# A change to a kernel

A Trainium2 kernel in Tile. Each change is traced through the code before it is run; then its result is given, and at the end why.

## The inputs

From the reference program:

~~~python
D_MODEL = 1024
BATCH = 1
SEQ = 256
DEPTH = 2
HEAD_DIM = 64
GLA_HEADS = 4
GLA_DK = 64
GLA_DV = 128
GLA_GATE_RANK = 16
GLA_GATE_NORM = 16.0
GLA_CHUNK = 64
MOBA_HEADS = 4
MOBA_BLOCK = 256
MOBA_TOPK = 3
MOBA_Q_CHUNK = 16
DSA_HEADS = 4
DSA_TOPK = 256
IDX_HEADS = 8
IDX_DIM = 64
DSA_Q_CHUNK = 64
ROPE_THETA = 500000.0
ROPE_FRACTION = 4
MIX_WIDTH = GLA_HEADS * GLA_DV + MOBA_HEADS * HEAD_DIM + DSA_HEADS * HEAD_DIM
N_EXPERTS = 16
N_GROUPS = 4
EXPERTS_PER_GROUP = N_EXPERTS // N_GROUPS
TOP_K = 2
D_FF = 512
DN_ALPHA = (2 * DEPTH) ** 0.25
DN_BETA = (8 * DEPTH) ** -0.25
LN_EPS = 1e-5
RMS_EPS = 1e-6
IN_WIDTHS = (
    GLA_HEADS * GLA_DK, GLA_HEADS * GLA_DK, GLA_HEADS * GLA_DV, GLA_GATE_RANK, GLA_HEADS * GLA_DV,
    MOBA_HEADS * HEAD_DIM, MOBA_HEADS * HEAD_DIM, MOBA_HEADS * HEAD_DIM,
    DSA_HEADS * HEAD_DIM, DSA_HEADS * HEAD_DIM, DSA_HEADS * HEAD_DIM,
    IDX_HEADS * IDX_DIM, IDX_DIM, IDX_HEADS,
)
IN_WIDTH = sum(IN_WIDTHS)
def setup_inputs(seed: int = 0) -> dict:
    key = jax.random.key(seed)
    ks = jax.random.split(key, 16)
    f32 = jnp.float32
    def normal(k, shape, scale):
        return jax.random.normal(k, shape, f32) * scale
    x = normal(ks[0], (BATCH, SEQ, D_MODEL), 1.0)
    offsets = jax.random.randint(ks[1], (BATCH, 1), 0, 4096, dtype=jnp.int32)
    positions = offsets + jnp.arange(SEQ, dtype=jnp.int32)[None, :]
    w_in = normal(ks[2], (DEPTH, D_MODEL, IN_WIDTH), D_MODEL ** -0.5)
    gla_gate_up = normal(ks[3], (DEPTH, GLA_GATE_RANK, GLA_HEADS * GLA_DK), GLA_GATE_RANK ** -0.5)
    gla_gate_bias = normal(ks[4], (DEPTH, GLA_HEADS * GLA_DK), 0.1)
    gla_norm_gain = 1.0 + normal(ks[5], (DEPTH, GLA_DV), 0.01)
    w_out = normal(ks[6], (DEPTH, MIX_WIDTH, D_MODEL), MIX_WIDTH ** -0.5 * DN_BETA)
    ln_mix_g = 1.0 + normal(ks[7], (DEPTH, D_MODEL), 0.01)
    ln_mix_b = normal(ks[8], (DEPTH, D_MODEL), 0.01)
    router_w = normal(ks[9], (D_MODEL, N_EXPERTS), D_MODEL ** -0.5)
    router_bias = normal(ks[10], (N_EXPERTS,), 0.01)
    w_expert_gate = normal(ks[11], (DEPTH, N_EXPERTS, D_MODEL, D_FF), D_MODEL ** -0.5)
    w_expert_up = normal(ks[12], (DEPTH, N_EXPERTS, D_MODEL, D_FF), D_MODEL ** -0.5)
    w_expert_down = normal(ks[13], (DEPTH, N_EXPERTS, D_FF, D_MODEL), D_FF ** -0.5 * DN_BETA)
    ln_ffn_g = 1.0 + normal(ks[14], (DEPTH, D_MODEL), 0.01)
    ln_ffn_b = normal(ks[15], (DEPTH, D_MODEL), 0.01)
    return {'x': x, 'positions': positions, 'w_in': w_in, 'gla_gate_up': gla_gate_up,
            'gla_gate_bias': gla_gate_bias, 'gla_norm_gain': gla_norm_gain, 'w_out': w_out,
            'ln_mix_g': ln_mix_g, 'ln_mix_b': ln_mix_b, 'router_w': router_w,
            'router_bias': router_bias, 'w_expert_gate': w_expert_gate,
            'w_expert_up': w_expert_up, 'w_expert_down': w_expert_down,
            'ln_ffn_g': ln_ffn_g, 'ln_ffn_b': ln_ffn_b}
def setup_inputs(seed=0):
    import zlib
    import numpy as np
    out = dict(_drawn_inputs(seed))
    spreads = {}
    factors = {'gla_norm_gain': 16.294}
    for name, (base, spread) in spreads.items():
        noise = np.random.default_rng([zlib.crc32(name.encode()), seed]).standard_normal(out[name].shape)
        drawn = base * np.exp(spread * noise) if base else spread * noise
        out[name] = __import__('jax').numpy.asarray(drawn.astype(out[name].dtype))
    for name, factor in factors.items():
        out[name] = (out[name] * factor).astype(out[name].dtype)
    return out
~~~

## The kernel

This version passes the check below. Parts that the changes do not touch are left out, as marked.

~~~python
import math
from contextlib import ExitStack
import concourse.bass as bass
import concourse.tile as tile
from concourse import mybir
from concourse._compat import with_exitstack
F32 = mybir.dt.float32
F32R = mybir.dt.float32r
BF = mybir.dt.bfloat16
I32 = mybir.dt.int32
AF = mybir.ActivationFunctionType
OP = mybir.AluOpType
AX = mybir.AxisListType
P = 128
D = 1024
KT = D // P
L = 256
NT = L // P
DEPTH = 2
IN_W = 3672
E = 16
FF = 512
CAP = 64
ALPHA = (2 * DEPTH) ** 0.25
LN_EPS = 1e-5
RMS_EPS = 1e-6
BIG = 1e30
SENT = -3e38
THETA = 500000.0
TWO_PI = 2.0 * math.pi
CHUNKS = {"I": ([(3088, 584)], (3, 3, 2), (292, 292)), "GV": ([(512, 528)], (3, 3, 2), (264, 264)),
          "GK": ([(0, 512)], (4, 4), (512,)), "S": ([(2320, 512)], (4, 4), (512,)),
          "V": ([(2064, 256), (2832, 256)], (4, 4), (512,)), "M": ([(1552, 512)], (4, 4), (512,)),
          "GG": ([(1040, 512)], (4, 4), (512,))}
ORDER = ("I", "M", "V", "GV", "S", "GK", "GG")
OUT_ORDER = (6, 4, 0, 2)
NFEED = 15
EXTRA = ((0, "g", 2, "44", 2), (1, "d", 1, "22", 6), (2, "u", 2, "22", 6), (0, "g", 3, "42", 9), (0, "u", 1, "44", 9),
         (0, "d", 3, "22", 9), (1, "u", 1, "22", 9))
N_T1 = 6
N_T2 = 18
N_T4 = 8
N_SM = 12
N_WS = 3
N_FIRST = 4
N_AHEAD = 4
LAG = 2000.0
TRIG = 8000.0
N_FILL = 2
N_LAST = 2
N_WARM = 8
N_WARM2 = 3
P_OVER = 6
N_P0 = 512
class Order:
    HOP = 100.0
    FAR = 170.0
    NEAR = {"PE": 0.0, "ACT": 0.0, "DVE": 125.0, "POOL": 100.0}
    SETS = {AF.Exp: 0, AF.Ln: 1, AF.Sigmoid: 2, AF.Silu: 3, AF.Sin: 4}
    def __init__(self, nc):
        self.nc = nc
        self.clk = {"PE": 0.0, "ACT": 0.0, "DVE": 0.0, "POOL": 0.0}
        self.ready = {}
        self.banks = [0.0] * 8
        self.held = {}
        self.tasks = []
        self.table = None
        self.pe = _Lane(self, nc.tensor, "PE")
        self.act = _Lane(self, nc.scalar, "ACT")
        self.dve = _Lane(self, nc.vector, "DVE")
        self.pool = _Lane(self, nc.gpsimd, "POOL")
    def when(self, aps):
        return max([self.ready[a.tensor.name][0] for a in aps if a.tensor.name in self.ready], default=0.0) + self.HOP
# ... lines 74 to 86 left out
    def mark(self, name, lane):
        self.ready[name] = (self.clk[lane], lane)
    def take(self, name):
        self.banks.remove(min(self.banks))
        self.held[name] = 0.0
    def free(self, *aps):
        for a in aps:
            self.banks.append(self.held.pop(a.tensor.name))
    def due(self, want):
        if want is None:
            return 0.0
        if isinstance(want, int):
            free = sorted(self.banks)
            return free[want - 1] + self.HOP if len(free) >= want else None
        if isinstance(want, float):
# ... lines 102 to 111 left out
    def spawn(self, gen):
        t = [gen, None]
        if self._step(t):
            self.tasks.append(t)
    def _step(self, t):
        try:
            t[1] = next(t[0])
            return True
        except StopIteration:
            return False
    def poll(self):
        moved = True
        while moved:
            moved = False
            for t in list(self.tasks):
                d = self.due(t[1])
                if d is not None and d <= self.clk["PE"]:
                    if not self._step(t):
                        self.tasks.remove(t)
                    moved = True
                    break
# ... lines 133 to 149 left out
    def __init__(self, order, eng, lane):
        self.o, self.e, self.lane = order, eng, lane
    def cost(self, name, out, ins, kw, scalars=0):
        def free(a):
            n = 1
            for s in a.shape[1:]:
                n *= s
            return n
# ... lines 158 to 196 left out
def trunk_kernel(ctx, tc, x, positions, w_in, gate_up, gate_bias, norm_gain, w_out, ln_mix_g, ln_mix_b,
                 router_w, router_bias, w_eg, w_eu, w_ed, ln_ffn_g, ln_ffn_b, out, manual=True, dbg=None):
    nc = tc.nc
    cp = ctx.enter_context(tc.tile_pool(name="cp", bufs=1))
    fp = ctx.enter_context(tc.tile_pool(name="fp", bufs=NFEED))
    wp = ctx.enter_context(tc.tile_pool(name="wp", bufs=1))
    pp = ctx.enter_context(tc.tile_pool(name="pp", bufs=8, space=bass.MemoryType.PSUM))
    ctx.enter_context(tc.manual_schedule())
    od = Order(nc)
    pe, act, dve, pool = od.pe, od.act, od.dve, od.pool
    def dram(a, off, *dims):
        return bass.AP(tensor=a.tensor, offset=a.offset + off, ap=[list(d) for d in dims])
    def bank(name="ps"):
        b = pp.tile([P, 512], F32, name=name, tag="ps")
        od.take(b.tensor.name)
        return b
    def t2(name, shape=(P, 512), dt=F32):
        return wp.tile(list(shape), dt, name=name, tag="t2", bufs=N_T2)
    def t4(name, shape, dt=F32):
        return wp.tile(list(shape), dt, name=name, tag="t4", bufs=N_T4)
    def t1(name, shape, dt=F32):
        return wp.tile(list(shape), dt, name=name, tag="t1", bufs=N_T1)
    def sm(name, n, dt=F32, parts=P):
        return wp.tile([parts, n], dt, name=name, tag="sm", bufs=N_SM)
    def hT4(name, dt):
        return t4(name, (P, 4, L), dt)
    specs = []
    def w_cols(arr, layer, rows, width, r0, nk, cols):
        o = 0
        res = []
        for c, n in cols:
            res.append(((slice(0, nk), slice(o, o + n)), dram(arr, layer * rows * width + r0 * P * width + c,
                                                              [width, P], [P * width, nk], [1, n])))
            o += n
        return res, nk, o
    def w_pair(arr, l, p, rows, width, r0, nk):
        res = []
        for i in range(2):
            res.append(((slice(i * nk, i * nk + nk), slice(0, width)),
                        dram(arr, (l * E + 2 * p + i) * rows * width + r0 * P * width,
                             [width, P], [P * width, nk], [1, width])))
        return res, 2 * nk, width
    for l in range(DEPTH):
        for key in ORDER:
            cols, groups, _ = CHUNKS[key]
            k0 = 0
            for i, nk in enumerate(groups):
                specs.append(((l, key, i), w_cols(w_in, l, D, IN_W, k0, nk, cols)))
                k0 += nk
        for k0 in OUT_ORDER:
            specs.append(((l, "O", k0), w_cols(w_out, l, D, D, k0, 2, [(0, D)])))
        for p in range(E // 2):
            for nm, arr in (("g", w_eg), ("u", w_eu)):
                for i in range(4):
                    specs.append(((l, nm, p, i), w_pair(arr, l, p, D, FF, 2 * i, 2)))
            for k in range(4):
                u = w_pair(w_ed, l, p, FF, D, k, 1)
                if (p, k) == (E // 2 - 1, 3):
                    u = [((slice(0, 2), slice(512 * n, 512 * n + 512)),
                          dram(w_ed, ((l * E + 2 * p) * FF + k * P) * D + 512 * n, [D, P], [FF * D, 2], [1, 512]))
                         for n in range(2)], 2, D
                specs.append(((l, "d", p, k), u))
    feed = {}
    issued = [0]
    extra = {(l, nm, p, i) for l in range(DEPTH) for p, nm, i, _, _ in EXTRA}
    known = dict(specs)
    def more_extra(l, step):
        for p, nm, i, where, when in EXTRA:
            if when == step:
                parts, nk, w = known[l, nm, p, i]
                ts = []
                for (_, src), tag in zip(parts, where):
                    if tag == "4":
                        t = t4("wx", (P, D))
                        nc.sync.dma_start(t.rearrange("p (a n) -> p a n", n=w), src)
                        ts += [t[:, 0:512], t[:, 512:1024]]
                    else:
                        for j in range(2):
                            ts.append(t2("wx"))
                            nc.sync.dma_start(ts[-1], src[:, j] if nk == 4 else src[:, 0, 512 * j:512 * j + 512])
                feed[l, nm, p, i] = ts
    def more(n=1):
        for _ in range(n):
            while issued[0] < len(specs) and specs[issued[0]][0] in extra:
                issued[0] += 1
            if issued[0] >= len(specs):
                return
            key, (parts, nk, w) = specs[issued[0]]
            issued[0] += 1
            t = fp.tile([P, nk, w], F32, name="wf", tag="wf")
            for (ks, cs), src in parts:
                nc.sync.dma_start(t[:, ks, cs], src)
            feed[key] = t
    def tap(name, ap):
        if dbg is not None and name in dbg:
            nc.sync.dma_start(dbg[name], ap)
    h = []
    for t in range(NT):
        z = t4("h", (P, D))
        for n in range(2):
            nc.sync.dma_start(z[:, 512 * n:512 * n + 512], dram(x, t * P * D + 512 * n, [D, P], [1, 512]))
        h.append(z)
        more(1)
        od.ready[z.tensor.name] = (3500.0 + 3900.0 * t, "SP")
        od.ready[feed[specs[t][0]].tensor.name] = (5900.0 + 3900.0 * t, "SP")
    def lnvec(arr, l, name):
        g = t4(name, (P, D))
        nc.gpsimd.dma_start(g[0:1], dram(arr, l * D, [D, 1], [1, D]))
        nc.gpsimd.partition_broadcast(g, g[0:1])
        return g
    posi = cp.tile([P, NT], I32, name="posi")
    nc.scalar.dma_start(posi, dram(positions, 0, [1, P], [P, NT]))
    lnr = t1("lnr", (6 * KT + DEPTH, P))
    rw = cp.tile([P, KT, E], F32, name="rw")
    rb = cp.tile([P, E], F32, name="rb")
    gup = cp.tile([17, 256], F32, name="gup")
    def gate_weights(l):
        nc.sync.dma_start(gup[0:16], dram(gate_up, l * 16 * 256, [256, 16], [1, 256]))
        nc.sync.dma_start(gup[16:17], dram(gate_bias, l * 256, [256, 1], [1, 256]))
    more(N_FIRST)
    for i, (arr, l) in enumerate(((ln_mix_g, 0), (ln_mix_b, 0), (ln_mix_g, 1), (ln_mix_b, 1),
                                  (ln_ffn_g, 0), (ln_ffn_b, 0))):
        nc.sync.dma_start(lnr[i * KT:(i + 1) * KT], dram(arr, l * D, [P, KT], [1, P]))
    nc.sync.dma_start(lnr[6 * KT:6 * KT + DEPTH], dram(norm_gain, 0, [P, DEPTH], [1, P]))
    nc.sync.dma_start(rw, dram(router_w, 0, [E, P], [P * E, KT], [1, E]))
    nc.sync.dma_start(rb, dram(router_bias, 0, [0, P], [1, E]))
    gate_weights(0)
    more(NFEED - 2 - N_FIRST)
    ones = cp.tile([P, P], F32, name="ones")
    nc.gpsimd.memset(ones, 1.0)
    ident = cp.tile([P, P], F32, name="ident")
    nc.gpsimd.affine_select(out=ident, in_=ones, pattern=[[-1, P]], compare_op=OP.is_equal, fill=0.0,
                            base=0, channel_multiplier=1)
    madd = cp.tile([P, L], F32, name="madd")
    nc.gpsimd.memset(madd, 0.0)
    nc.gpsimd.affine_select(out=madd[:, P:], in_=madd[:, P:], pattern=[[-1, P]], compare_op=OP.is_ge,
                            fill=-BIG, base=0, channel_multiplier=1)
    triu = cp.tile([P, P], F32, name="triu")
    nc.gpsimd.affine_select(out=triu, in_=ones, pattern=[[1, P]], compare_op=OP.is_ge, fill=0.0,
                            base=0, channel_multiplier=-1)
    nc.gpsimd.memset(triu[0:64, 64:128], 0.0)
    trium = cp.tile([P, P], I32, name="trium")
    nc.gpsimd.tensor_copy(trium, triu)
    strict = cp.tile([P, P], BF, name="strict")
    strf = t1("strf", (P, P))
    nc.gpsimd.affine_select(out=strf, in_=ones, pattern=[[1, P]], compare_op=OP.is_gt, fill=0.0,
                            base=0, channel_multiplier=-1)
    nc.gpsimd.tensor_copy(strict, strf)
    ones_b = cp.tile([P, P], BF, name="ones_b")
    nc.gpsimd.tensor_copy(ones_b, ones)
    iota = cp.tile([P, CAP], F32, name="iota")
    nc.gpsimd.iota(iota, pattern=[[1, CAP]], base=0, channel_multiplier=0, allow_small_or_imprecise_dtypes=True)
    pref = cp.tile([P, E], F32, name="pref")
    nc.gpsimd.iota(pref, pattern=[[-1, E]], base=E, channel_multiplier=0, allow_small_or_imprecise_dtypes=True)
    below = cp.tile([P, 4, 4], I32, name="below")
    bel = sm("bel", 16)
    nc.gpsimd.affine_select(out=bel.rearrange("p (a j) -> p a j", j=4), in_=ones[:, 0:16].rearrange("p (a j) -> p a j", j=4),
                            pattern=[[1, 4], [-1, 4]], compare_op=OP.is_gt, fill=0.0, base=0, channel_multiplier=0)
    nc.gpsimd.tensor_copy(below.rearrange("p a j -> p (a j)"), bel)
    mhalf = cp.tile([P, 8], F32, name="mhalf")
    nc.gpsimd.memset(mhalf, -0.5)
    rc = cp.tile([P, NT, 16], F32, name="rc")
    rs = cp.tile([P, NT, 2, 8], F32, name="rs")
    def trig_tables():
        def free():
            return od.clk["DVE"] <= od.clk["PE"] + 300
# ... lines 363 to 370 left out
        yield free
        turns = sm("turns", 16)
        dve.tensor_scalar(turns, ang[:, 0:16], 1.0 / TWO_PI, None, op0=OP.mult)
        turni = sm("turni", 16, I32)
        dve.tensor_copy(turni, turns)
        dve.tensor_copy(turns, turni)
        yield free
# ... lines 378 to 385 left out
        def wrapped(a, n):
            dve.tensor_scalar(wrap[:, 0:n], a, math.pi, -TWO_PI, op0=OP.is_gt, op1=OP.mult)
            dve.tensor_add(a, a, wrap[:, 0:n])
# ... lines 389 to 405 left out
    def mm(o, a, b, start=True, stop=True):
        pe.matmul(o, a, b, start=start, stop=stop, skip_group_check=True)
    def tr(o, i):
        pe.transpose(o, i, ident[:i.shape[0], :i.shape[0]])
    cols = cp.tile([P, 6 * KT + DEPTH], F32, name="cols")
    lnT = cols[:, 0:6 * KT].rearrange("p (l g k) -> p l g k", l=3, g=2)
    rwc = cp.tile([P, KT, 2 * E], F32, name="rwc")
    nc.gpsimd.memset(rwc, 0.0)
    fold = cp.tile([P, E], F32, name="fold")
# ... lines 415 to 419 left out
    rbe = cp.tile([P, E], F32, name="rbe")
# ... lines 421 to 434 left out
        b_ = bank("rw")
# ... lines 436 to 444 left out
    def rope(y, off, nh, t):
        v = y[:, off:off + nh * 64].rearrange("p (h d) -> p h d", d=64)
        sw = bass.AP(tensor=y.tensor, offset=y.offset + off + 8, ap=[y.ap[0], [64, nh], [-8, 2], [1, 8]])
        ra = wp.tile([P, 128], F32, name="ra", tag="rp", bufs=2)[:, 0:nh * 16].rearrange("p (h j) -> p h j", h=nh)
        rb_ = wp.tile([P, 128], F32, name="rb", tag="rp", bufs=2)[:, 0:nh * 16].rearrange("p (h j) -> p h j", h=nh)
        dve.tensor_mul(ra, v[:, :, 0:16], rc[:, t, None, :].to_broadcast([P, nh, 16]))
        dve.tensor_mul(rb_.rearrange("p h (a j) -> p h a j", a=2), sw,
                       rs[:, t, None, :, :].to_broadcast([P, nh, 2, 8]))
        dve.tensor_add(v[:, :, 0:16], ra, rb_)
    def warm(n):
        b_ = bank("warm")
        for i in range(n):
            mm(b_[:, 0:L], ident, madd)
        od.free(b_)
    def split(ps, hi, lo, eng=dve, scale=None):
        if scale is not None:
            act.activation(hi, ps, AF.Copy, scale=scale)
            eng.scalar_tensor_tensor(lo, ps, scale, hi.bitcast(F32), op0=OP.mult, op1=OP.subtract)
            return
        act.activation(hi, ps, AF.Copy)
        eng.tensor_sub(lo, ps, hi.bitcast(F32))
    class Pieces:
        def __init__(self, plan, ahead):
            self.plan, self.ahead, self.made, self.i, self.j = plan, ahead, {}, 0, 0
            self.left = {}
            for key, _, _, _ in plan:
                self.left[key] = self.left.get(key, 0) + 1
        def fill(self, eng=dve):
            while self.i < len(self.plan) and self.i < self.j + self.ahead:
# ... lines 474 to 485 left out
                self.i += 1
        def next(self):
            self.fill()
            r = self.made.pop(self.j)
            self.j += 1
            return r
    def ln_stats(mv, st):
        dve.bn_aggr(mv[:, 0:2], st)
        dve.tensor_scalar(mv[:, 2:3], mv[:, 1:2], LN_EPS, None, op0=OP.add)
        pool.tensor_tensor(mv[:, 3:4], mv[:, 2:3], mhalf[:, 0:1], op=OP.pow)
# ... lines 496 to 536 left out
        b_ = bank("pv")
# ... lines 538 to 553 left out
    def weight_pieces(l):
        plan = []
        for key in ORDER:
            _, groups, cols = CHUNKS[key]
            for i, nk in enumerate(groups):
                plan += [((l, key, i), kk, cols[0] * j, n) for kk in range(nk) for j, n in enumerate(cols)]
        for k0 in OUT_ORDER:
            plan += [((l, "O", k0), kk, 512 * n, 512) for kk in range(2) for n in range(2)]
        return Pieces(plan, N_WS)
    def halves(l):
        return [hT4("hhi", F32R) for _ in range(2)], [hT4("hlo", F32R) for _ in range(2)]
    def split_t(l, t, z, hhi, hlo, affine, halves=(0, 1)):
        for kk in halves:
# ... lines 567 to 601 left out
        def leave(t, c0, c1, q):
            q.dma_start(dram(out, t * P * D + c0, [D, P], [1, c1 - c0]), z[t][:, c0:c1])
# ... lines 604 to 624 left out
    for l in range(DEPTH):
        done = set()
        def project(widths, res, first):
            yield 2 * len(widths)
            ps = [[bank("pj") for _ in widths] for _ in range(NT)]
# ... lines 630 to 659 left out
        def indexer(ps):
# ... lines 661 to 663 left out
            for t in range(NT):
                yq = t2("yq")
                yk = wp.tile([P, P], F32, name="yk", tag="yk", bufs=2)
# ... lines 667 to 734 left out
        def decays(ps):
# ... lines 736 to 790 left out
            done.add("decays")
        def project_gk(res):
            yield 2
            bq, bk = bank("gq"), bank("gk")
# ... lines 795 to 807 left out
        def linear(bq, bk):
# ... lines 809 to 847 left out
            S = []
# ... lines 849 to 897 left out
            done.add("og")
        def qk(ps, res, key):
            qkT = t4("qkT", (P, 4, L))
            ys = []
# ... lines 902 to 921 left out
        def values(ps):
            for t in range(NT):
                v = t2("v")
                act.activation(v, ps[t][0], AF.Copy)
                od.free(ps[t][0])
                vt.append(v)
            done.add("v")
            yield vt
        mixS, mixM, mixG = [], [], []
        def attend(key, deps, res, v0, madds, mixed):
            yield lambda: all(d in done for d in deps)
            yield [res[0]] + list(madds) + vt
            yield from softmax_pv(done, res[0], vt, v0, madds, mixed)
# ... lines 935 to 959 left out
        def out_mm(t, n, ah, al, w, first, last):
            sl = slice(t * P, (t + 1) * P)
            mm(po[t][n], ah[:, sl], w[0], start=first, stop=False)
            mm(po[t][n], ah[:, sl], w[1], start=False, stop=False)
            mm(po[t][n], al[:, sl], w[0], start=False, stop=last)
# ... lines 965 to 1026 left out
        mvs, pls = [sm("mv", 5) for _ in range(NT)], []
        def close_mix(late):
            zT = [hT4("zT", F32) for _ in range(2)]
            sts = [sm("st", 12).rearrange("p (a b) -> p a b", a=2) for _ in range(NT)]
            lgs, lsb = {}, {}
            def add_in(t, n):
                zs = h[t][:, 512 * n:512 * n + 512]
                dve.scalar_tensor_tensor(zs, zs, ALPHA, po[t][n], op0=OP.mult, op1=OP.add)
                od.free(po[t][n])
            def stat(t, n):
                dve.bn_stats(sts[t][:, n], h[t][:, 512 * n:512 * n + 512])
            def turned(t, kk):
                b_ = bank("tr")
                b3 = b_.rearrange("p (a n) -> p a n", a=4)
                for k in range(4):
                    tr(b3[:, k], h[t][:, (4 * kk + k) * P:(4 * kk + k + 1) * P])
                act.activation(zT[kk][:, :, t * P:(t + 1) * P], b3, AF.Copy)
                od.free(b_)
            def logits(t, kk):
                if kk == 0:
                    lgs[t] = bank("lgT")
                for j in range(4):
                    mm(lgs[t][32 * j:32 * j + 32, 0:P], rwc[:, 4 * kk + j], zT[kk][:, j, t * P:(t + 1) * P],
                       start=kk == 0, stop=kk == 1)
                if kk == 1:
                    lsb[t] = t1("lsb", (P, P))
                    act.activation(lsb[t], lgs[t][:, 0:P], AF.Copy)
                    od.free(lgs[t])
            def summed(t):
                pls.append(bank("lg"))
                mm(pls[t][:, 0:E], lsb[t], fold)
            def late_mm(n):
                for n_, ah, al, w, last in late:
                    if n_ == n:
                        out_mm(1, n, ah, al, w, False, last)
# ... lines 1062 to 1086 left out
        for i in range(2):
            tap(f"mS{l}{i}", mixS[i].bitcast(F32))
            tap(f"mM{l}{i}", mixM[i].bitcast(F32))
            tap(f"mG{l}{i}", mixG[i].bitcast(F32))
        od.run()
        more_extra(l, 9)
        lg = sm("lg", 32)
        for t in range(NT):
            dve.scalar_tensor_tensor(lg[:, t * E:(t + 1) * E], pls[t][:, 0:E], mvs[t][:, 3:4], rbe,
                                     op0=OP.mult, op1=OP.add)
            od.free(pls[t])
        sc = sm("sc", 32)
        act.activation(sc, lg, AF.Sigmoid)
        for t in range(NT):
            act.activation(h[t], h[t], AF.Identity, scale=mvs[t][:, 3:4], bias=mvs[t][:, 4:5])
        z = []
        def residual():
            g1, b1 = lnvec(ln_mix_g, l, "g1"), lnvec(ln_mix_b, l, "b1")
            z.extend(t4("z", (P, D)) for _ in range(NT))
            for t in range(NT):
                pool.tensor_mul(z[t], h[t], g1)
                pool.tensor_add(z[t], z[t], b1)
                tap(f"hm{l}{t}", z[t])
        warm(N_WARM)
        sel = sm("sel", 32)
        sel3 = sel.rearrange("p (t e) -> p t e", t=NT)
        sel4 = sel.rearrange("p (g e) -> p g e", e=4)
        dve.tensor_add(sel3, sc.rearrange("p (t e) -> p t e", t=NT), rb[:, None, :].to_broadcast([P, NT, E]))
        sums = sm("sums", 48).rearrange("p (g n) -> p g n", n=6)
        dve.tensor_add(sums[:, :, 0:2], sel4[:, :, 0:2], sel4[:, :, 2:4])
        dve.tensor_add(sums[:, :, 2:4], sel4[:, :, 0::2], sel4[:, :, 1::2])
        rev = bass.AP(tensor=sel.tensor, offset=sel.offset + 3, ap=[sel.ap[0], [4, 8], [-1, 2]])
        dve.tensor_add(sums[:, :, 4:6], sel4[:, :, 0:2], rev)
        gt, ge = (t1(nm, (P, 8, 4, 4)) for nm in ("gt", "ge"))
        xa, xj = (sel4[:, :, :, None].to_broadcast([P, 8, 4, 4]), sel4[:, :, None, :].to_broadcast([P, 8, 4, 4]))
        gs = sm("gs", 8)
# ... lines 1123 to 1128 left out
        at = sm("at", 8)
# ... lines 1130 to 1148 left out
        dve.tensor_add(pos, pos, pc[:, 0:32])
        comb = sm("comb", 32)
        comb3 = comb.rearrange("p (t e) -> p t e", t=NT)
        def slots(p):
            G = t1("G", (P, NT, 2, CAP))
            for t in range(NT):
                ps_ = pos[:, t * E + 2 * p:t * E + 2 * p + 2][:, :, None].to_broadcast([P, 2, CAP])
                dve.tensor_tensor(G[:, t], iota[:, None, :].to_broadcast([P, 2, CAP]), ps_, op=OP.is_equal)
            return G
        def gather(p, G):
            xT = t4("xT", (P, KT, P))
            for kk in range(2):
                b_ = bank("xT")
                b3 = b_.rearrange("p (a n) -> p a n", a=4)
                for k in range(4):
                    for t in range(NT):
                        mm(b3[:, k], h[t][:, (4 * kk + k) * P:(4 * kk + k + 1) * P],
                           G[:, t].rearrange("p a b -> p (a b)"), start=t == 0, stop=t == NT - 1)
                for k in range(4):
                    g_, c_ = lnT[:, l, 0, 4 * kk + k:4 * kk + k + 1], lnT[:, l, 1, 4 * kk + k:4 * kk + k + 1]
                    if kk == 0:
                        act.activation(xT[:, 4 * kk + k], b3[:, k], AF.Identity, scale=g_, bias=c_)
                    else:
                        dve.tensor_scalar(xT[:, 4 * kk + k], b3[:, k], g_, c_, op0=OP.mult, op1=OP.add)
                od.free(b_)
            return xT
        def weights(p, G):
            Gw = t1("Gw", (P, NT, 2, CAP))
            for t in range(NT):
                cs_ = comb[:, t * E + 2 * p:t * E + 2 * p + 2][:, :, None].to_broadcast([P, 2, CAP])
                dve.tensor_mul(Gw[:, t], G[:, t], cs_)
            return Gw
        def by_slot(Gw):
            b_ = bank("sT")
            for t in range(NT):
                tr(b_[:, t * P:(t + 1) * P], Gw[:, t].rearrange("p a b -> p (a b)"))
            sT = t1("sT", (P, L), F32R)
            ws = sm("ws", 1)
            dve.tensor_scalar(sT, b_[:, 0:L], 0.0, None, op0=OP.is_gt)
            dve.tensor_reduce(ws, b_[:, 0:L], AX.X, OP.add)
            od.free(b_)
            return sT, ws
        def place(b_, t, n, yt, sT, parts=(0, 1), start=True):
            for i in parts:
                mm(b_, sT[:, t * P:(t + 1) * P], yt[n][i], start=start and i == 0, stop=i == 1)
        def scatter(p, yt, sT):
            for t in range(NT):
                for n in range(2):
                    b_ = bank("sc")
                    place(b_, t, n, yt, sT)
                    zs = z[t][:, 512 * n:512 * n + 512]
                    if p == 0:
                        dve.scalar_tensor_tensor(zs, zs, ALPHA, b_,
                                                 op0=OP.mult, op1=OP.add)
                    else:
                        dve.tensor_add(zs, zs, b_)
                    od.free(b_)
        def overflow():
            with tc.If(rmax > CAP):
                hTo = [hT4("hTo", F32) for _ in range(2)]
                for t in range(NT):
                    for kk in range(2):
                        b_ = bank("tr")
                        b3 = b_.rearrange("p (a n) -> p a n", a=4)
                        for k in range(4):
                            tr(b3[:, k], h[t][:, (4 * kk + k) * P:(4 * kk + k + 1) * P])
                        for k in range(4):
                            act.activation(hTo[kk][:, k, t * P:(t + 1) * P], b3[:, k], AF.Identity,
                                           scale=lnT[:, l, 0, 4 * kk + k:4 * kk + k + 1],
                                           bias=lnT[:, l, 1, 4 * kk + k:4 * kk + k + 1])
                        od.free(b_)
                for e in range(E):
                    gu = {}
                    for nm, arr in (("g", w_eg), ("u", w_eu)):
                        for t in range(NT):
                            gu[nm, t] = bank("gu")
                        for k in range(KT):
                            w = t2("wo")
                            nc.gpsimd.dma_start(w, dram(arr, ((l * E + e) * D + k * P) * FF, [FF, P], [1, FF]))
                            for t in range(NT):
                                mm(gu[nm, t], hTo[k // 4][:, k % 4, t * P:(t + 1) * P], w,
                                   start=k == 0, stop=k == KT - 1)
                    aTs = []
                    for t in range(NT):
                        av = t2("act")
                        act.activation(av, gu["g", t], AF.Silu)
                        dve.tensor_mul(av, av, gu["u", t])
                        od.free(gu["g", t], gu["u", t])
                        b_ = bank("aT")
                        b3 = b_.rearrange("p (a n) -> p a n", a=4)
                        for f in range(4):
                            tr(b3[:, f], av[:, f * P:(f + 1) * P])
                        aT = t2("actT", (P, 4, P))
                        act.activation(aT, b3, AF.Copy)
                        od.free(b_)
                        aTs.append(aT)
                    for n in range(2):
                        py = [bank("y") for _ in range(NT)]
                        for k in range(4):
                            w = t2("wo")
                            nc.gpsimd.dma_start(w, dram(w_ed, ((l * E + e) * FF + k * P) * D + 512 * n, [D, P], [1, 512]))
                            for t in range(NT):
                                mm(py[t], aTs[t][:, k], w, start=k == 0, stop=k == 3)
                        for t in range(NT):
                            zs = z[t][:, 512 * n:512 * n + 512]
                            dve.scalar_tensor_tensor(zs, py[t], over[:, t * E + e:t * E + e + 1], zs,
                                                     op0=OP.mult, op1=OP.add)
                        od.free(*py)
        G = slots(0)
        xT = gather(0, G)
        dve.tensor_mul(comb, hot, sc)
        den = sm("den", NT)
        dve.tensor_reduce(den, comb3, AX.X, OP.add)
        dve.reciprocal(den, den)
        dve.tensor_mul(comb3, comb3, den[:, :, None].to_broadcast([P, NT, E]))
        over = sm("over", 32)
        dve.scalar_tensor_tensor(over, pos, float(CAP), comb, op0=OP.is_ge, op1=OP.mult)
# ... lines 1266 to 1269 left out
        dve.tensor_copy(cnti, cnt)
        late = None
        rmax = None
        for p in range(E // 2):
            gu = []
            for nm in ("g", "u"):
                b_ = bank("gu")
                for i in range(4):
                    u = feed.pop((l, nm, p, i))
                    for k in (2 * i, 2 * i + 1):
                        for e in range(2):
                            mm(b_[64 * e:64 * e + 64], xT[:, k, 64 * e:64 * e + 64], u[2 * e + k % 2] if type(u) is list else u[:, 2 * e + k % 2],
                               start=k == 0, stop=k == KT - 1)
                    if type(u) is not list:
                        more()
                gu.append(b_)
                if nm == "g":
                    av = t2("act")
                    act.activation(av, b_, AF.Silu)
                    Gw = weights(p, G)
                    if p + 1 < E // 2:
                        G = slots(p + 1)
            if p == 0:
                residual()
            dve.tensor_mul(av, av, gu[1])
            od.free(*gu)
            sT, ws = by_slot(Gw)
            if p + 1 < E // 2 and p != P_OVER:
                xT = gather(p + 1, G)
            b_ = bank("aT")
            b3 = b_.rearrange("p (a n) -> p a n", a=4)
            for f in range(4):
                tr(b3[:, f], av[:, f * P:(f + 1) * P])
            aT = t2("actT", (P, 4, P))
            act.activation(aT, b3, AF.Copy)
            od.free(b_)
            if late:
                scatter(*late)
            if p == E // 2 - 1:
                sb = {}
                for n in range(2):
                    sb[0, n] = bank("sc")
                    mm(sb[0, n], ident, z[0][:, 512 * n:512 * n + 512], start=True, stop=False)
            py = [bank("y") for _ in range(2)]
            for k in range(4):
                u = feed.pop((l, "d", p, k))
                for n in range(2):
                    for e in range(2):
                        mm(py[n][64 * e:64 * e + 64], aT[:, k, 64 * e:64 * e + 64],
                           u[2 * e + n] if type(u) is list else u[:, e, 512 * n:512 * n + 512],
                           start=k == 0, stop=k == 3)
                if type(u) is not list:
                    more()
            yt = [[t2("yt", dt=F32R) for _ in range(2)] for _ in range(2)]
            for n in range(2):
                split(py[n], *yt[n], scale=ws)
            od.free(*py)
            late = p, yt, sT
            if p == P_OVER:
                xT = gather(p + 1, G)
                scatter(*late)
                late = None
                overflow()
                g2, b2 = lnvec(ln_ffn_g, l, "g2"), lnvec(ln_ffn_b, l, "b2")
                if l + 1 < DEPTH:
                    gate_weights(l + 1)
            if p == 0:
                rmax = nc.values_load(cnti[0:1, 0:1], min_val=0, max_val=L)
        last = l == DEPTH - 1
        if not last:
            pieces = weight_pieces(l + 1)
            hhi, hlo = halves(l + 1)
            pieces.ahead = N_FILL
            pieces.fill(pool)
        _, yt, sT = late
        for t, n, i in ((0, 0, 0), (1, 0, None), (0, 0, 1), (0, 1, 0), (1, 0, 0), (1, 0, 1), (0, 1, 1), (1, 1, None),
                        (1, 1, 0), (1, 1, 1)):
# ... lines 1347 to 1349 left out
            else:
                place(sb[t, n], t, n, yt, sT, (i,), False)
        if last:
            finish(z, sb, g2, b2)
            break
        warm(N_WARM2)
        def close(t, z, hhi, hlo, nxt=l + 1, sb=sb, g2=g2, b2=b2):
            st = sm("st", 12).rearrange("p (a b) -> p a b", a=2)
            mv = sm("mv", 5)
            for n in range(2):
                yield sb[t, n]
                yield "DVE", 100.0
                dve.bn_stats(st[:, n], sb[t, n])
            ln_stats(mv, st)
            yield mv
            if t == 0:
                for n in range(2):
                    c = slice(512 * n, 512 * n + 512)
                    dve.scalar_tensor_tensor(z[:, c], sb[t, n], mv[:, 0:1], g2[:, c], op0=OP.subtract, op1=OP.mult)
                    dve.scalar_tensor_tensor(z[:, c], z[:, c], mv[:, 3:4], b2[:, c], op0=OP.mult, op1=OP.add)
                    od.free(sb[t, n])
                    od.spawn(split_t(nxt, t, z, hhi, hlo, None, (n,)))
                    yield "DVE", 100.0
            else:
                dve.tensor_scalar(mv[:, 4:5], mv[:, 0:1], mv[:, 3:4], -1.0, op0=OP.mult, op1=OP.mult)
                for n in range(2):
                    act.activation(z[:, 512 * n:512 * n + 512], sb[t, n], AF.Identity, scale=mv[:, 3:4], bias=mv[:, 4:5])
                    od.free(sb[t, n])
                begun.add(("st", nxt))
                od.spawn(split_t(nxt, t, z, hhi, hlo, 2, (1,)))
                yield from split_t(nxt, t, z, hhi, hlo, 2, (0,))
                yield lambda: f"hT{nxt}{t}1" in od.ready
                pool.tensor_mul(z, z, g2)
                pool.tensor_add(z, z, b2)
        for t in range(NT):
            od.spawn(close(t, z[t], hhi, hlo))
        h = z
_INS = ['x', 'positions', 'w_in', 'gla_gate_up', 'gla_gate_bias', 'gla_norm_gain', 'w_out', 'ln_mix_g', 'ln_mix_b',
        'router_w', 'router_bias', 'w_expert_gate', 'w_expert_up', 'w_expert_down', 'ln_ffn_g', 'ln_ffn_b']
def kernel(**inputs):
    import numpy as _np
    import concourse.bacc as _bacc
    from concourse.bass_utils import run_bass_kernel_spmd as _run
    nc = _bacc.Bacc("TRN2", target_bir_lowering=False, num_devices=1)
    arrays, args = {}, []
    for name in _INS:
        a = _np.ascontiguousarray(inputs[name])
        arrays[f"in_{name}_dram"] = a
        args.append(nc.dram_tensor(f"in_{name}_dram", a.shape, mybir.dt.from_np(a.dtype), kind="ExternalInput").ap())
    args.append(nc.dram_tensor("out_0_dram", (1, L, D), F32, kind="ExternalOutput").ap())
# ... lines 1400 to 1404 left out
~~~

## The check

Each version is built for the chip and then run in the instruction-level simulator with its race detector on. The run must end, and the outputs must be finite and agree with the reference within bounds. A version can fail by a data race, a semaphore race, a deadlock, NaN or inf, wrong values, a read of memory that it has not written, or a refusal by the build. The simulator fills memory that was never written with NaN and refuses most reads of bytes that still belong to an earlier tile. Tile gives a tile its slot at its first write; tiles of one tag take their slots in the order in which the code first writes them, while other ready work may be reordered; a deadlock over slots is found when the kernel is built. The race detector takes semaphore waits and drains, with what follows from them, as order. Queue order serves between TensorE's matmuls and transposes, except in the row-tile case below; on another engine it does not order a compute instruction's write after an earlier compute instruction's read, whatever the distance. It also counts as data races, when nothing orders them, two engines on one PSUM bank and 32-partition quadrant, reads included; two matmuls from different row tiles of one tiling mode into one bank and quadrant; and two Pool instructions in which different Q7 cores both read or both write the same 16 partitions, the cores being counted from each operand's start partition. A wait on an engine's compute instruction covers its earlier compute instructions. Most reads of SBUF or PSUM bytes last written under another tensor's name are refused, padding included.

## Change 1, to the kernel above

~~~diff
--- before.py
+++ after.py
@@ -1,3 +1,4 @@
+import itertools
 import math
 from contextlib import ExitStack
 import concourse.bass as bass
@@ -35,22 +36,27 @@
 ORDER = ("I", "M", "V", "GV", "S", "GK", "GG")
 OUT_ORDER = (6, 4, 0, 2)
 NFEED = 15
-EXTRA = ((0, "g", 2, "44", 2), (1, "d", 1, "22", 6), (2, "u", 2, "22", 6), (0, "g", 3, "42", 9), (0, "u", 1, "44", 9),
-         (0, "d", 3, "22", 9), (1, "u", 1, "22", 9))
-N_T1 = 6
-N_T2 = 18
+EXTRA = ((2, "u", 0, "44", 2), (2, "d", 1, "22", 6), (0, "d", 3, "22", 7), (1, "d", 2, "22", 7), (1, "g", 3, "44", 9),
+         (0, "g", 2, "42", 9), (1, "u", 0, "22", 9))
+N_T1 = 4
+N_T2 = 20
 N_T4 = 8
 N_SM = 12
-N_WS = 3
+N_WS = 5
 N_FIRST = 4
-N_AHEAD = 4
+N_AHEAD = 6
 LAG = 2000.0
 TRIG = 8000.0
-N_FILL = 2
+N_FILL = 1
 N_LAST = 2
 N_WARM = 8
 N_WARM2 = 3
 P_OVER = 6
+OVER_AT = 1
+LANES = "AAAA", "AADD"
+V_AT = "u"
+P_VEC1 = 4, 1
+P_VEC2 = 5, 2
 N_P0 = 512
 class Order:
     HOP = 100.0
@@ -299,11 +305,12 @@
         more(1)
         od.ready[z.tensor.name] = (3500.0 + 3900.0 * t, "SP")
         od.ready[feed[specs[t][0]].tensor.name] = (5900.0 + 3900.0 * t, "SP")
-    def lnvec(arr, l, name):
-        g = t4(name, (P, D))
-        nc.gpsimd.dma_start(g[0:1], dram(arr, l * D, [D, 1], [1, D]))
-        nc.gpsimd.partition_broadcast(g, g[0:1])
-        return g
+    def lnvecs(arrs, l):
+        t = fp.tile([P, 2, D], F32, name="vec", tag="wf")
+        for i, arr in enumerate(arrs):
+            nc.gpsimd.dma_start(t[0:1, i], dram(arr, l * D, [D, 1], [1, D]))
+            nc.gpsimd.partition_broadcast(t[:, i], t[0:1, i])
+        return t[:, 0], t[:, 1]
     posi = cp.tile([P, NT], I32, name="posi")
     nc.scalar.dma_start(posi, dram(positions, 0, [1, P], [P, NT]))
     lnr = t1("lnr", (6 * KT + DEPTH, P))
@@ -1100,13 +1107,12 @@
         for t in range(NT):
             act.activation(h[t], h[t], AF.Identity, scale=mvs[t][:, 3:4], bias=mvs[t][:, 4:5])
         z = []
-        def residual():
-            g1, b1 = lnvec(ln_mix_g, l, "g1"), lnvec(ln_mix_b, l, "b1")
-            z.extend(t4("z", (P, D)) for _ in range(NT))
-            for t in range(NT):
-                pool.tensor_mul(z[t], h[t], g1)
-                pool.tensor_add(z[t], z[t], b1)
-                tap(f"hm{l}{t}", z[t])
+        def residual(t, n):
+            c = slice(512 * n, 512 * n + 512)
+            r = t2("res")
+            dve.scalar_tensor_tensor(r, h[t][:, c], ALPHA, g1[:, c], op0=OP.mult, op1=OP.mult)
+            dve.scalar_tensor_tensor(r, b1[:, c], ALPHA, r, op0=OP.mult, op1=OP.add)
+            dve.tensor_add(z[t][:, c], z[t][:, c], r)
         warm(N_WARM)
         sel = sm("sel", 32)
         sel3 = sel.rearrange("p (t e) -> p t e", t=NT)
@@ -1155,7 +1161,7 @@
                 ps_ = pos[:, t * E + 2 * p:t * E + 2 * p + 2][:, :, None].to_broadcast([P, 2, CAP])
                 dve.tensor_tensor(G[:, t], iota[:, None, :].to_broadcast([P, 2, CAP]), ps_, op=OP.is_equal)
             return G
-        def gather(p, G):
+        def gather(p, G, between=None, lanes=None):
             xT = t4("xT", (P, KT, P))
             for kk in range(2):
                 b_ = bank("xT")
@@ -1166,11 +1172,13 @@
                            G[:, t].rearrange("p a b -> p (a b)"), start=t == 0, stop=t == NT - 1)
                 for k in range(4):
                     g_, c_ = lnT[:, l, 0, 4 * kk + k:4 * kk + k + 1], lnT[:, l, 1, 4 * kk + k:4 * kk + k + 1]
-                    if kk == 0:
+                    if (lanes or ("AAAA", "DDDD"))[kk][k] == "A":
                         act.activation(xT[:, 4 * kk + k], b3[:, k], AF.Identity, scale=g_, bias=c_)
                     else:
                         dve.tensor_scalar(xT[:, 4 * kk + k], b3[:, k], g_, c_, op0=OP.mult, op1=OP.add)
                 od.free(b_)
+                if kk == 0 and between:
+                    between()
             return xT
         def weights(p, G):
             Gw = t1("Gw", (P, NT, 2, CAP))
@@ -1191,24 +1199,27 @@
         def place(b_, t, n, yt, sT, parts=(0, 1), start=True):
             for i in parts:
                 mm(b_, sT[:, t * P:(t + 1) * P], yt[n][i], start=start and i == 0, stop=i == 1)
-        def scatter(p, yt, sT):
-            for t in range(NT):
+        def scatter(p, yt, sT, tiles=range(NT)):
+            if p == 0:
+                z.extend(t4("z", (P, D)) for _ in range(NT))
+            for t in tiles:
                 for n in range(2):
                     b_ = bank("sc")
                     place(b_, t, n, yt, sT)
                     zs = z[t][:, 512 * n:512 * n + 512]
                     if p == 0:
-                        dve.scalar_tensor_tensor(zs, zs, ALPHA, b_,
-                                                 op0=OP.mult, op1=OP.add)
+                        act.activation(zs, b_, AF.Copy)
                     else:
                         dve.tensor_add(zs, zs, b_)
                     od.free(b_)
         def overflow():
+            banks = [bank("ov") for _ in range(6)]
+            turns = itertools.cycle(banks)
             with tc.If(rmax > CAP):
                 hTo = [hT4("hTo", F32) for _ in range(2)]
                 for t in range(NT):
                     for kk in range(2):
-                        b_ = bank("tr")
+                        b_ = next(turns)
                         b3 = b_.rearrange("p (a n) -> p a n", a=4)
                         for k in range(4):
                             tr(b3[:, k], h[t][:, (4 * kk + k) * P:(4 * kk + k + 1) * P])
@@ -1216,12 +1227,11 @@
                             act.activation(hTo[kk][:, k, t * P:(t + 1) * P], b3[:, k], AF.Identity,
                                            scale=lnT[:, l, 0, 4 * kk + k:4 * kk + k + 1],
                                            bias=lnT[:, l, 1, 4 * kk + k:4 * kk + k + 1])
-                        od.free(b_)
                 for e in range(E):
                     gu = {}
                     for nm, arr in (("g", w_eg), ("u", w_eu)):
                         for t in range(NT):
-                            gu[nm, t] = bank("gu")
+                            gu[nm, t] = next(turns)
                         for k in range(KT):
                             w = t2("wo")
                             nc.gpsimd.dma_start(w, dram(arr, ((l * E + e) * D + k * P) * FF, [FF, P], [1, FF]))
@@ -1233,17 +1243,15 @@
                         av = t2("act")
                         act.activation(av, gu["g", t], AF.Silu)
                         dve.tensor_mul(av, av, gu["u", t])
-                        od.free(gu["g", t], gu["u", t])
-                        b_ = bank("aT")
+                        b_ = next(turns)
                         b3 = b_.rearrange("p (a n) -> p a n", a=4)
                         for f in range(4):
                             tr(b3[:, f], av[:, f * P:(f + 1) * P])
                         aT = t2("actT", (P, 4, P))
                         act.activation(aT, b3, AF.Copy)
-                        od.free(b_)
                         aTs.append(aT)
                     for n in range(2):
-                        py = [bank("y") for _ in range(NT)]
+                        py = [next(turns) for _ in range(NT)]
                         for k in range(4):
                             w = t2("wo")
                             nc.gpsimd.dma_start(w, dram(w_ed, ((l * E + e) * FF + k * P) * D + 512 * n, [D, P], [1, 512]))
@@ -1253,7 +1261,7 @@
                             zs = z[t][:, 512 * n:512 * n + 512]
                             dve.scalar_tensor_tensor(zs, py[t], over[:, t * E + e:t * E + e + 1], zs,
                                                      op0=OP.mult, op1=OP.add)
-                        od.free(*py)
+            od.free(*banks)
         G = slots(0)
         xT = gather(0, G)
         dve.tensor_mul(comb, hot, sc)
@@ -1282,6 +1290,10 @@
                                start=k == 0, stop=k == KT - 1)
                     if type(u) is not list:
                         more()
+                    if (p, nm, i) == (P_OVER + 1, "g", OVER_AT):
+                        overflow()
+                    if p == P_OVER and nm == V_AT:
+                        residual(i // 2, i % 2)
                 gu.append(b_)
                 if nm == "g":
                     av = t2("act")
@@ -1289,27 +1301,37 @@
                     Gw = weights(p, G)
                     if p + 1 < E // 2:
                         G = slots(p + 1)
-            if p == 0:
-                residual()
             dve.tensor_mul(av, av, gu[1])
             od.free(*gu)
             sT, ws = by_slot(Gw)
-            if p + 1 < E // 2 and p != P_OVER:
-                xT = gather(p + 1, G)
-            b_ = bank("aT")
-            b3 = b_.rearrange("p (a n) -> p a n", a=4)
-            for f in range(4):
-                tr(b3[:, f], av[:, f * P:(f + 1) * P])
-            aT = t2("actT", (P, 4, P))
-            act.activation(aT, b3, AF.Copy)
-            od.free(b_)
-            if late:
-                scatter(*late)
+            def turn():
+                b_ = bank("aT")
+                b3 = b_.rearrange("p (a n) -> p a n", a=4)
+                for f in range(4):
+                    tr(b3[:, f], av[:, f * P:(f + 1) * P])
+                aT = t2("actT", (P, 4, P))
+                act.activation(aT, b3, AF.Copy)
+                od.free(b_)
+                made.append(aT)
+            made = []
             if p == E // 2 - 1:
                 sb = {}
                 for n in range(2):
                     sb[0, n] = bank("sc")
                     mm(sb[0, n], ident, z[0][:, 512 * n:512 * n + 512], start=True, stop=False)
+                    if n == 0:
+                        turn()
+            elif p == P_OVER:
+                scatter(*late, (0,))
+                turn()
+                scatter(*late, (1,))
+            elif late:
+                xT = gather(p + 1, G)
+                turn()
+                scatter(*late)
+            else:
+                xT = gather(p + 1, G, turn)
+            aT, = made
             py = [bank("y") for _ in range(2)]
             for k in range(4):
                 u = feed.pop((l, "d", p, k))
@@ -1319,18 +1341,21 @@
                            u[2 * e + n] if type(u) is list else u[:, e, 512 * n:512 * n + 512],
                            start=k == 0, stop=k == 3)
                 if type(u) is not list:
-                    more()
+                    if (p, k) == P_VEC1:
+                        g1, b1 = lnvecs((ln_mix_g, ln_mix_b), l)
+                    elif (p, k) == P_VEC2:
+                        g2, b2 = lnvecs((ln_ffn_g, ln_ffn_b), l)
+                    else:
+                        more()
             yt = [[t2("yt", dt=F32R) for _ in range(2)] for _ in range(2)]
             for n in range(2):
                 split(py[n], *yt[n], scale=ws)
             od.free(*py)
             late = p, yt, sT
             if p == P_OVER:
-                xT = gather(p + 1, G)
-                scatter(*late)
+                xT = gather(p + 1, G, lambda: scatter(p, yt, sT), LANES)
                 late = None
-                overflow()
-                g2, b2 = lnvec(ln_ffn_g, l, "g2"), lnvec(ln_ffn_b, l, "b2")
+                more()
                 if l + 1 < DEPTH:
                     gate_weights(l + 1)
             if p == 0:
@@ -1383,6 +1408,7 @@
                 pool.tensor_add(z, z, b2)
         for t in range(NT):
             od.spawn(close(t, z[t], hhi, hlo))
+        more()
         h = z
 _INS = ['x', 'positions', 'w_in', 'gla_gate_up', 'gla_gate_bias', 'gla_norm_gain', 'w_out', 'ln_mix_g', 'ln_mix_b',
         'router_w', 'router_bias', 'w_expert_gate', 'w_expert_up', 'w_expert_down', 'ln_ffn_g', 'ln_ffn_b']
~~~

### Trace

1. The diff, hunk by hunk.
 - `import itertools`.
 - Constants: `EXTRA` is re-chosen (one step number is new, 7). `N_T1` 6→4, `N_T2` 18→20, `N_WS` 3→5, `N_AHEAD` 4→6, `N_FILL` 2→1. New: `OVER_AT`, `LANES`, `V_AT`, `P_VEC1`, `P_VEC2`.
 - `lnvec` (two `t4` tiles) becomes `lnvecs` (one `wf` tile).
 - `residual` moves from Pool to DVE, with a `t2` scratch `r`.
 - `gather` gains `between` and `lanes`.
 - `scatter` gains `tiles`, creates `z`, and for `p == 0` does an ACT copy.
 - `overflow` takes six banks and cycles them; it is now called at p=7, "g", i=1.
 - The expert loop is reordered around `turn()`. `more()` is replaced by `lnvecs` in two places and called in two new ones.

2. Arithmetic. The old scatter for p=0 gave `z = ALPHA*(h*g1+b1) + b_`. The new one copies `b_` into `z`. `residual(i // 2, i % 2)` at p=6, "u" visits (0,0), (0,1), (1,0), (1,1). It forms `h*ALPHA*g1`, then `b1*ALPHA + r`, and adds that to `z`. Each half is visited once. `h` holds the normalised rows from the `AF.Identity` activation and is not written in the loop. The sum is the same, in another order.

3. Who writes `z` first? Iteration p=1 has `late = (0, yt, sT)` and calls `scatter(*late)`, which extends `z` and writes both halves of both tiles. p=2..5 add experts 1..4. At p=6 the residual comes first, then `scatter(*late, (0,))` and `(1,)` for expert 5, and the lambda `scatter(p, yt, sT)` for expert 6. The overflow adds at p=7 "g", and `mm(sb[0, n], ident, z[0]...)` reads `z` after that in code. Every read follows a write.

4. `turn` and `made`. p=0 takes the `else` branch, with `turn` as `between`. p=1..5 take `elif late`, p=6 its own branch, and p=7 the first, where `turn()` runs for n=0 only. Each path appends exactly one item, so `aT, = made` unpacks. `xT` for p+1 is made in all branches except p=6, where `gather(p + 1, G, lambda..., LANES)` makes it later, and p=7, which needs none.

5. `t1` with four slots. In order: G0, Gw0, G1, sT0, Gw1, G2, sT1, Gw2. At the first write of sT1 the live tiles are sT0 (scatter 0 comes later) and G2, so sT1 is the third. At Gw2, sT0 has been read by scatter 0; live are sT1, G2, Gw2. At p=6, sT6 joins sT5 and G7: three. At p=7 sT6 is dead. Strict rotation also works: sT1 (index 6) follows G1 (index 2), read by `weights(1)` and `gather(1)` before it. The count fits, and nothing waits on a later reader. Hidden users in `linear` and `decays` cannot be counted.

6. `t4`, eight slots. After step 9: h (2), the `(2,"u",0)` pair (2), the `(1,"g",3)` pair (2), one from `(0,"g",2,"42")`, giving 7; xT0 makes 8. p=0 consumes the "42" tile before xT1, so xT1 is again the eighth. p=1 consumes the `(1,"g",3)` pair; then h 2, wx 2, xT2, z 2 give 7. At the overflow: h 2, z 2, xT7, hTo 2 give 7. It fits.

7. `t2`, twenty slots. Wx tiles: `(2,"d",1)` 4, `(0,"d",3)` 4, `(1,"d",2)` 4, `(0,"g",2)` 2, `(1,"u",0)` 4, total 18. At p=0, g2's two are consumed before `av`, leaving 16, plus av and aT. Then d3's four go before the four `yt`: 12+4 = 16. It fits; the old table also held 18, in 18 slots. Between steps 7 and 9 twelve are held instead of eight, next to pieces whose tags are in left-out lines; that cannot be counted.

8. Is step 7 ever called? Only `more_extra(l, 9)` is printed; the calls for 2 and 6 must be in left-out lines, as the passing code popped those keys. A call for 7 is not shown. If it were missing, `feed.pop((0,"d",3))` would raise a KeyError. The lines are left out, so no finding rests on this.

9. Space in bytes per partition. fp 15·8192 = 122880. t4 32768. t2 40960. t1 4096. sm 12·192 = 2304. rp and yk 2048. The printed cp tiles sum to about 7264. Total 212320. The Trainium skill's SBUF page gives 224 KiB less 16 KiB of descriptor scratch, about 208 KiB. Growth is +4096−2048 = 2048, leaving about 500 for any left-out tile. The total is tight but within the limit. The pieces cannot have a tag of their own that scales with `N_WS`: three pairs of 2 KiB would already have broken the old total, so they share a counted tag.

10. `wf`, fifteen slots. A vec tile is [P,2,1024] f32, 8 KiB, equal to the largest feed. `(4,"d",1)` and `(5,"d",2)` are not in `EXTRA`, so both branches run and `g1`, `g2` exist before use. Feeds fall to 14, then 13. After the residual has read `g1`/`b1`, `more()` at the end of p=6 takes feeds to 14 beside vec2.

11. The last `more()`, after `od.spawn(close(...))`: a fifteenth feed while vec2 still has readers in `close`, whose generators have only reached their first yield. Can this close a cycle? The DMA on the SP queue waits for a `wf` slot, at worst for vec2. Its readers are the DVE operations for t=0 and `pool.tensor_mul(z, z, g2)` / `tensor_add` for t=1. They need `sb`, `mv` and the transposes of the next layer's `h`, not that DMA. Matmuls ahead on PE read feeds already loaded (14 of them). Later SP DMAs queue behind, but the readers need none of them. No cycle appears in the printed lines.

12. PSUM in the overflow. At p=7, "g", i=1, one bank `b_` accumulates; six more make seven of eight, so `od.take` finds banks. Each expert draws 10: gu 0–3, aT 4–5, py 6–7 (banks 0,1), then 8–9 (banks 2,3). Banks 0 and 1 held gu["g",0] and gu["g",1], read by the Silu earlier in code. gu["u"] in 2,3 is read by `tensor_mul` before py. Reuse is within one tile, so Tile orders it. The open group in `b_` is in another bank and is not cleared.

13. `LANES[1] = "AADD"`: ACT reads columns k=0,1 of a bank, and DVE reads k=2,3 of the same bank and quadrants. The Trainium skill's PSUM page says that two engines reading one bank × quadrant collide, even at disjoint columns. Is there an order? Both read one tile `b_`, and Tile serialises any pair of engines on one bank within a tensor, tracked by bank and not by bytes. That orders the DVE reads after the ACT reads.

14. Operands. ACT copies PSUM to SBUF; DVE `scalar_tensor_tensor` works on SBUF, all starting at partition 0. `partition_broadcast(t[:, i], t[0:1, i])` has the earlier form, after the DMA into its own row. Pool touches no PSUM.

15. `over` and `rmax` are read later than before, but no `sm` tile is created between the old place and the new one (ws7 comes after). The register guards the same `If`.

16. Weighing. No printed line yields a certain fault. The riskiest new access is the split read of one bank under `LANES`, closed by Tile's bank-level tracking of `b_`. Next come the `more()` ahead of vec2's readers, closed by step 11, and the tight space and hidden step 7. The forecast is a pass; what remains open is a slot deadlock or a build refusal in left-out lines.

Verdict before the run: it passes the check (chance of passing: 72 in 100).

### Result

The version passed the check.

## Why change 1 passed

A near version deadlocked:

~~~text
DeadlockException: Deadlock detected!
Tile tr_3127 (needed by I-3124, BassTileConditionalBlock from kernel.py::1215) is waiting for a slot of tag 'ps' of pool 'pp' (bufs=8); only 1 of that tag's slots is held (by gu_3111), but this control-flow block can't start until as many are free as its body uses.
If the tiles on a line above must be live at the same time, raise bufs= for their tag or give some of them another tag.
  line 1426, in kernel: with tile.TileContext(nc) as tc:
~~~

From that version to this one (the hunks that bear on the fault; one other is left out):

~~~diff
--- before.py
+++ after.py
@@ -1213,9 +1214,11 @@
                     od.free(b_)
         def overflow():
+            banks = [bank("ov") for _ in range(6)]
+            turns = itertools.cycle(banks)
             with tc.If(rmax > CAP):
                 hTo = [hT4("hTo", F32) for _ in range(2)]
                 for t in range(NT):
                     for kk in range(2):
-                        b_ = bank("tr")
+                        b_ = next(turns)
                         b3 = b_.rearrange("p (a n) -> p a n", a=4)
                         for k in range(4):
@@ -1225,10 +1228,9 @@
                                            scale=lnT[:, l, 0, 4 * kk + k:4 * kk + k + 1],
                                            bias=lnT[:, l, 1, 4 * kk + k:4 * kk + k + 1])
-                        od.free(b_)
                 for e in range(E):
                     gu = {}
                     for nm, arr in (("g", w_eg), ("u", w_eu)):
                         for t in range(NT):
-                            gu[nm, t] = bank("gu")
+                            gu[nm, t] = next(turns)
                         for k in range(KT):
                             w = t2("wo")
@@ -1242,6 +1244,5 @@
                         act.activation(av, gu["g", t], AF.Silu)
                         dve.tensor_mul(av, av, gu["u", t])
-                        od.free(gu["g", t], gu["u", t])
-                        b_ = bank("aT")
+                        b_ = next(turns)
                         b3 = b_.rearrange("p (a n) -> p a n", a=4)
                         for f in range(4):
@@ -1249,8 +1250,7 @@
                         aT = t2("actT", (P, 4, P))
                         act.activation(aT, b3, AF.Copy)
-                        od.free(b_)
                         aTs.append(aT)
                     for n in range(2):
-                        py = [bank("y") for _ in range(NT)]
+                        py = [next(turns) for _ in range(NT)]
                         for k in range(4):
                             w = t2("wo")
@@ -1262,5 +1262,5 @@
                             dve.scalar_tensor_tensor(zs, py[t], over[:, t * E + e:t * E + e + 1], zs,
                                                      op0=OP.mult, op1=OP.add)
-                        od.free(*py)
+            od.free(*banks)
         G = slots(0)
         xT = gather(0, G)
~~~

The likeliest break was calling `overflow()` at `(p, nm, i) == (P_OVER + 1, "g", OVER_AT)`, while the "g" accumulation in `b_` is open and holds a `ps` bank. The rule comes from the message, which says of this block and tag `ps`: "this control-flow block can't start until as many are free as its body uses".

In the near version the body made its own tiles with `bank("tr")`, `bank("gu")`, `bank("aT")` and `bank("y")`. Its build stopped with `tr_3127` waiting, although only `gu_3111` was held. With bufs=8, seven slots were free, so the body was likely charged all eight; the message does not print the count. `gu_3111` is read only after its later matmuls, which come after the block, so neither could proceed.

This version makes `banks = [bank("ov") for _ in range(6)]` and the body only takes `next(turns)`. Six tiles beside the one `gu` make seven of eight, so the block can start; `od.free(*banks)` follows the `If`.

The original kernel used the same body, but called `overflow()` at the end of p=6, after `od.free(*py)`, when no accumulation was open.

Another risk, the ACT and DVE reads of one bank under `LANES`, also passed the check.

On a chip. No chip run of this version is shown, and a pass in the simulator leaves that open.

The trace in hindsight. Step 12 decided it: seven of eight banks. It tied that count to `od.take`, not to Tile's rule for the control-flow block, which the near version's message shows.

False, step 12: "gu 0–3, aT 4–5, py 6–7 (banks 0,1)". The `hTo` loop draws four first, so expert 0 gets gu 4,5,0,1, aT 2,3, py 4,5 then 0,1; the quoted banks hold only for every third expert (from expert 2). The reuse argument survives.

Miscounted, step 6: "xT1 is again the eighth". The last readers of xT0 are the "u" matmuls of p=0, which come before `gather(1, ...)`, so the live tiles are h 2, wx 4 and xT1, seven. The conclusion that it fits stands.

Steps 5, 7, 8 and 9 rested partly on left-out lines. The pass settles for the check that step 7 of `more_extra` is called, space suffices, and the final `more()` closes no cycle.

To carry over. When a Tile `If` is moved to a place where an accumulation is open, count the PSUM slots its body uses against those still free. Tiles made before the block and reused in turn bound that count.
